# A change to a kernel

A Trainium2 kernel in raw Bass. Each change is traced through the code before it is run; then its result is given, and at the end why.

## The inputs

From the reference program:

~~~python
D_MODEL = 1024
BATCH = 1
SEQ = 512
DEPTH = 2
N_A_LAYERS = DEPTH // 2
N_B_LAYERS = DEPTH - N_A_LAYERS
Q_BLOCK = 128
NEG_INF = -1e30
NORM_EPS = 1e-6
NSA_HEADS = 16
NSA_GROUPS = 4
NSA_HPG = NSA_HEADS // NSA_GROUPS
NSA_DH = 64
CMP_BLOCK = 32
CMP_STRIDE = 16
CMP_HIDDEN = 256
SLC_BLOCK = 64
SLC_TOP = 16
WINDOW = 512
FORCE_SCORE = 1e4
NSA_IN_WIDTH = NSA_HEADS * NSA_DH + 6 * NSA_GROUPS * NSA_DH + 3 * NSA_HEADS
MLA_HEADS = 8
QK_NOPE = 128
QK_ROPE = 64
MLA_V = 128
Q_LORA = 384
KV_LORA = 256
ROPE_THETA = 10000.0
FFN_HIDDEN = -(-8 * D_MODEL // (3 * 256)) * 256
_gather_bg = jax.vmap(jax.vmap(lambda src, idx: src[idx]))
N_MIXERS = 2
N_GDN_LAYERS = (DEPTH + N_MIXERS - 1) // N_MIXERS
N_GLA_LAYERS = DEPTH // N_MIXERS
CHUNK = 64
CONV_K = 4
GDN_HEADS = 8
GDN_DK = 128
GDN_DV = 256
GDN_KEY = GDN_HEADS * GDN_DK
GDN_VAL = GDN_HEADS * GDN_DV
GDN_QKV = 2 * GDN_KEY + GDN_VAL
GDN_IN = GDN_QKV + GDN_VAL + 2 * GDN_HEADS
GLA_HEADS = 4
GLA_DK = 128
GLA_DV = 256
def setup_inputs(seed=0):
    out = dict(first_inputs(seed))
    for name, value in second_inputs(seed + 1).items():
        if name != "x":
            out[name + "_2"] = value
    return out
def setup_inputs(seed=0):
    import zlib
    import numpy as np
    out = dict(_drawn_inputs(seed))
    spreads = {}
    factors = {'a_attn_norm': 3.999,
     'a_q_norm': 8.0,
     'a_kcmp_norm': 8.0,
     'a_kslc_norm': 8.0,
     'a_kwin_norm': 8.0,
     'a_cmp_pos_k': 8.0,
     'a_cmp_pos_v': 5.612,
     'a_cmp_k_b1': 8.0,
     'a_cmp_v_b1': 8.0,
     'kv_norm': 8.0,
     'kv_c_norm': 8.0,
     'kv_k_norm': 8.0,
     'b_attn_norm': 8.0,
     'b_q_a_norm': 8.0,
     'b_q_norm': 8.0,
     'gdn_norm_w_2': 8.0,
     'gla_b_gk_2': 6.682,
     'gla_norm_w_2': 8.0}
    for name, (base, spread) in spreads.items():
        noise = np.random.default_rng([zlib.crc32(name.encode()), seed]).standard_normal(out[name].shape)
        drawn = base * np.exp(spread * noise) if base else spread * noise
        out[name] = jnp.asarray(drawn.astype(out[name].dtype))
    for name, factor in factors.items():
        out[name] = (out[name] * factor).astype(out[name].dtype)
    return out
~~~

## The kernel

This version passes the check below. Parts that the changes do not touch are left out, as marked.

~~~python
from contextlib import ExitStack
import numpy as np
import concourse.bass as bass
from concourse import mybir
P = 128
F32, F32R = mybir.dt.float32, mybir.dt.float32r
ALU = mybir.AluOpType
ACT = mybir.ActivationFunctionType
AX_X = mybir.AxisListType.X
T = 512
D = 1024
TT = T // P
DC = D // P
# ... lines 14 to 22 left out
QLC, KVC = Q_LORA // P, KV_LORA // P
FFN = 2816
FC = FFN // P
GDN_HEADS, GDN_DK, GDN_DV = 8, 128, 256
# ... lines 27 to 33 left out
def vec_layout():
    at = 0
    for name, n in [
# ... lines 37 to 41 left out
        ("conv", 32 * 4), ("a_log", GDN_HEADS), ("dt_bias", GDN_HEADS), ("gdn_norm", 2),
# ... lines 43 to 48 left out
class Steps:
    def __init__(self, eng, sem):
        self.eng, self.sem, self.base, self.k, self.i, self.per = eng, sem, 0, 0, None, 0
    def begin(self, i, per, first=0):
        self.start = self.base + self.k
        self.base, self.k, self.i, self.per = self.start - first * per, 0, i, per
# ... lines 55 to 71 left out
def build_in(nc, io, ctx):
# ... lines 73 to 80 left out
    def S(name):
        if name not in sems:
            sems[name] = nc.alloc_semaphore(name + half[0])
        return sems[name]
# ... lines 85 to 88 left out
    ident = sb("ident", P)
# ... lines 90 to 96 left out
    hi_ring = [ctx.enter_context(nc.sbuf_tensor(f"panel{s}_upper", [P, TILES, P], F32R)) for s in range(SLOTS)]
# ... lines 98 to 101 left out
    ps = ctx.enter_context(nc.psum_tensor("ps", [P, 8, 512], F32))
    carved = [0]
    def fresh(at=0):
# ... lines 105 to 107 left out
        at = carved[0]
# ... lines 109 to 169 left out
    def diagonals(out, values, n):
        v = values.rearrange("p (t a) -> p t a", a=1).broadcast_to([P, n, P])
        return nc.vector.tensor_tensor(out, spread4(ident[:, :], n), v, ALU.mult)
# ... lines 173 to 242 left out
        before = [u for u in range(w) if TURNS[u][2] == TURNS[w][2]]
# ... lines 244 to 281 left out
        pieces, at = [], 0
# ... lines 283 to 295 left out
    def sp_nsa(sp):
        first = flat2(ring[0][:, :, :])
        def piece(n):
            cols = slice(n * 2 * KV_COLS, (n + 1) * 2 * KV_COLS)
            sp.dma_start(first[:, cols], io["nsa_w"][0, :, cols]).then_inc(landed[0] if n == 3 else S(f"n_piece{n}_landed"), 16)
# ... lines 301 to 327 left out
    def pe_nsa(pe):
# ... lines 329 to 370 left out
        def turn_keys(p, t):
            await_staged(pe, (p, t))
            await_turn_bank(pe, (p, t))
            for g in range(GROUPS):
                last = nc.tensor.transpose(ps[:, turn_bank((p, t)), tok(g)], staging_of((p, t))[:, tok(g)], ident[:])
            turned(last)
        def turn_queries(p, hb):
            await_staged(pe, (p, hb))
            await_turn_bank(pe, (p, hb))
            for pair in range(2):
                for tt in range(2):
                    last = nc.tensor.transpose(ps[:, turn_bank((p, hb)), tok(2 * pair + tt)], staging_of((p, hb))[:, tok(2 * tt + pair)], ident[:])
# ... lines 383 to 403 left out
        def turn_kcmp():
            pe.wait_ge(S("n_kcmp_staged"), 1)
            await_turn_bank(pe, "kcmp")
            turned(nc.tensor.transpose(ps[:, turn_bank("kcmp"), 0:P], kcmp_st, ident[:]))
# ... lines 408 to 416 left out
        def turn_pc(g):
            pe.wait_ge(S("n_pc"), g + 1)
            await_turn_bank(pe, ("pc", g))
            for t in range(TT):
                last = nc.tensor.transpose(ps[:, turn_bank(("pc", g)), tok(t)], flat2(cmp_e[:, t * HPG:(t + 1) * HPG, :]), ident[:])
# ... lines 422 to 430 left out
        for t in range(TT):
            last = nc.tensor.transpose(ps[:, turn_bank("gates"), t * 48:(t + 1) * 48], gate_rows[:, tok(t)], ident[0:3 * HEADS, 0:3 * HEADS])
# ... lines 433 to 494 left out
        def turn(v):
# ... lines 496 to 500 left out
            for ab in range(2):
                for tile in range(TT):
                    last = nc.tensor.transpose(ps[:, 4 + ab, tok(tile)], prob[v % NB][:, ab, tok(tile)], ident[:])
# ... lines 504 to 577 left out
    def act_nsa(act):
# ... lines 579 to 582 left out
        def upper(p):
            slot, i = nsa_slot(p)
            act.wait_ge(landed[slot], (act_panels.done[slot] + i + 1) * 16)
            nc.scalar.copy(hi_ring[slot][:, :, :], ring[slot][:, :, :]).then_inc(S("n_upper"), 1)
# ... lines 587 to 636 left out
        upper(N_VC)
        upper(N_KSL)
# ... lines 639 to 641 left out
        upper(N_KW)
# ... lines 643 to 653 left out
        upper(N_VSL)
# ... lines 655 to 660 left out
        upper(N_VW)
# ... lines 662 to 667 left out
        upper(N_Q0)
# ... lines 669 to 685 left out
        upper(N_Q[1])
# ... lines 687 to 692 left out
        upper(N_Q[2])
        upper(N_Q[3])
# ... lines 695 to 727 left out
        for v in range(STEPS):
# ... lines 729 to 741 left out
            if v % 8 == 6 and v < 32:
                upper(N_OUT + v // 8)
        upper_o(NPAIR - 1)
        nsa_passed(act_panels)
    def dve_nsa(dve, link):
        first, first_hi, first_lo = [flat2(r[0][:, :, :]) for r in (ring, hi_ring, lo_ring)]
        for k in range(DC):
            if k % 2 == 0:
# ... lines 750 to 755 left out
                link(high(first_hi[:, cols], first[:, cols]))
                low(first_lo[:, cols], first[:, cols], first_hi[:, cols]).then_inc(S("n_piece_split"), 1)
# ... lines 758 to 1168 left out
    def pe_ffn(pe, f):
# ... lines 1170 to 1194 left out
        def first(b):
# ... lines 1196 to 1241 left out
        first(PLAIN_PANELS)
        second(PLAIN_PANELS)
        fifth(PLAIN_PANELS)
        for b in range(PLAIN_PANELS, FC - 1):
            sixth(b)
            first(b + 1)
# ... lines 1248 to 1625 left out
    def pe_mla(pe):
# ... lines 1627 to 1647 left out
        def turn_kv(t):
            pe.wait_ge(S("m_zkv_out"), t + 1)
            for c in range(KVC):
                last = nc.tensor.transpose(ps[:, 2 * t + 1, c * P:(c + 1) * P], zst[:, t, LQ + c * P:LQ + (c + 1) * P], ident[:])
            last.then_inc(S("m_kv_turned"), 1)
        def turn_q(t):
            pe.wait_ge(S("m_zq_out"), t + 1)
            for c in range(QLC):
                last = nc.tensor.transpose(ps[:, 2 * t, c * P:(c + 1) * P], zst[:, t, c * P:(c + 1) * P], ident[:])
# ... lines 1657 to 1660 left out
        def unit(n):
# ... lines 1662 to 1679 left out
            first, chunks = (QLC, KVC) if b < 4 else (0, QLC)
            for k in range(chunks):
                at = k * 1024 + b % 2 * T if b < 4 else k * T
                f = first + k
# ... lines 1684 to 1686 left out
        def turn_heads(m):
# ... lines 1688 to 1698 left out
            for h in range(TT):
                last = nc.tensor.transpose(ps[:, 2 * t, h * P:(h + 1) * P], staging[m % 4][:, h * P:(h + 1) * P], ident[:])
# ... lines 1701 to 1739 left out
        def turn(v):
# ... lines 1741 to 1747 left out
            for ab in range(2):
                for kt in range(t + 1):
                    last = nc.tensor.transpose(ps[:, 4 + ab, tokens(kt)], mprob[v % 3][:, ab, tokens(kt)], ident[:])
# ... lines 1751 to 1797 left out
    def act_mla(act):
        def upper(p):
            slot, i = mla_slot(p)
            act.wait_ge(landed[slot], (act_panels.done[slot] + i + 1) * 16)
            hi, w = flat2(hi_ring[slot][:, :, :]), flat2(ring[slot][:, :, :])
            for cols, gain in mla_pieces(p):
                last = nc.scalar.activation(hi[:, cols], w[:, cols], ACT.Copy, scale=gain)
            last.then_inc(S("m_upper"), 1)
# ... lines 1806 to 1808 left out
        upper(0)
        upper(1)
        for c in range(4):
            upper_x(c)
        upper(2)
        for c in range(4, DC):
            upper_x(c)
        upper(3)
        upper(P_K)
        upper(P_V)
# ... lines 1819 to 1860 left out
        for n in range(V_FIRST, QR_FIRST):
# ... lines 1862 to 1867 left out
            if n == V_FIRST:
                upper(P_QR)
            if n == V_FIRST + 4:
                upper(P_Q0)
# ... lines 1872 to 1876 left out
        for n in range(QR_FIRST, Q_FIRST):
            square(n, n - 2 * TT)
            if n == QR_FIRST:
                upper(P_Q1)
# ... lines 1881 to 1926 left out
        at = q_inv[:, :, b * TT:(b + 1) * TT]
# ... lines 1928 to 2141 left out
    VC = GDN_DV // P
# ... lines 2143 to 2154 left out
    conv = [take(T) for _ in range(4)]
    gate_s = take(TT, GDN_DV)
# ... lines 2157 to 2165 left out
    vb = take(TT, GDN_DV)
# ... lines 2167 to 2171 left out
    vnew = [take(GDN_DV) for _ in range(2)]
    state = take(GDN_DV)
    y = take(TT, GDN_DV)
    y_hi, y_lo = [take(VC, T, parts=True)[1] for _ in range(2)]
# ... lines 2176 to 2185 left out
    def o_tile(t, last=False):
        if last:
            return ps[:, (4, 5, 7, 0)[t], 0:GDN_DV]
        return ps[:, 4 + t % 2, t // 2 * GDN_DV:(t // 2 + 1) * GDN_DV]
# ... lines 2190 to 2224 left out
    def pe_gdn(pe):
# ... lines 2226 to 2237 left out
        def project(h, c, k0, k1, first=False, gated=False):
            slot, bank = c // 2 + 1, PROJ_BANK + c % 2
            if k0 == 0:
                if gated and c < 2:
                    pe.wait_ge(S("g_gate"), c + 1)
                elif c < 2 and not first:
                    pe.wait_ge(S("g_added"), (h - 1) * DC + DC - 1 + c)
                if c >= 2:
                    pe.wait_ge(S("g_conv"), h * 4 + c - 1)
            w_hi, w_lo = split_ready(pe, slot, h) if k0 == 0 and c % 2 == 0 else (hi_ring[slot], lo_ring[slot])
            for k in range(k0, k1):
                last = mm3(ps[:, bank, :], (w_hi[:, c % 2 * DC + k, :], w_lo[:, c % 2 * DC + k, :]), (h_hi[:, k, :], h_lo[:, k, :]),
                           k == 0, k == DC - 1)
            if k1 == DC:
                last.then_inc(used[slot] if c % 2 else S("g_proj"), 1)
        def project_gate(h, t, k0=0, k1=DC):
# ... lines 2254 to 2260 left out
            for k in range(k0, k1):
                last = mm3(ps[:, PROJ_BANK + pair, t % 2 * GDN_DV:(t % 2 + 1) * GDN_DV], (h_hi[:, k, tok], h_lo[:, k, tok]), (w_hi[:, k, :], w_lo[:, k, :]),
# ... lines 2263 to 2272 left out
        def output_side(n, a):
# ... lines 2274 to 2279 left out
            for e in range(VC):
                pe.wait_ge(S("g_ysplit"), (GH - 1) * VC + a * VC + e + 1)
                last = mm3(ps[:, PROJ_BANK + n, cols], (w_hi[:, e * DC + n, :], w_lo[:, e * DC + n, :]), (y_hi[:, e, cols], y_lo[:, e, cols]),
                           e == 0, e == VC - 1)
            if a:
                last.then_inc(S("g_out"), 1)
        def output(p, n0, n1):
            w_hi, w_lo = split_ready(pe, GOUT, p) if n0 == 0 else (hi_ring[GOUT], lo_ring[GOUT])
            for n in range(n0, n1):
                if n >= 2:
                    pe.wait_ge(S("g_added"), DC + p * DC + n - 1)
                else:
                    pe.wait_ge(S("g_gate"), (p + 1) * VC + n + 1)
                for e in range(VC):
                    pe.wait_ge(S("g_ysplit"), p * VC + e + 1)
                    last = mm3(ps[:, PROJ_BANK + n % 2, :], (w_hi[:, e * DC + n, :], w_lo[:, e * DC + n, :]), (y_hi[:, e, :], y_lo[:, e, :]),
                               e == 0, e == VC - 1)
                last.then_inc(used[GOUT] if n == DC - 1 else S("g_out"), 1)
        def chain(i, p, h):
            def first_fill(part):
                if h is None:
                    if part == 0:
                        output(p, 0, 1)
                elif p is None:
                    project_gate(i, 0, part * DC // 2, (part + 1) * DC // 2)
                else:
                    output(p, part, part + 1)
            def fill(place):
                if h is None:
                    if place < DC:
                        output(p, place, place + 1)
                    if place == DC + 1:
                        pe_ln_mean(pe, 0, GDN_MEAN_BANK)
                elif place < 4:
                    if p is None:
                        project_gate(i, place)
                    else:
                        output(p, 2 * place, 2 * place + 2)
# ... lines 2318 to 2323 stand in the diff
                last = mm(ps[:, 3, tok], conv[1][:, tok], conv[1][:, tok], start=True, stop=True)
            last.then_inc(S("g_kk"), 1)
            if p is not None:
                pe.wait_ge(S("g_ysplit"), p * VC + VC)
            for t in range(TT):
                last = nc.tensor.transpose(ps[:, 7, t * P:(t + 1) * P], conv[1][:, t * P:(t + 1) * P], ident[:])
            last.then_inc(S("g_kt"), 1)
            for t in range(TT):
                tok = slice(t * P, (t + 1) * P)
                last = mm(ps[:, 0, tok], conv[1][:, tok], conv[0][:, tok], start=True, stop=True)
            last.then_inc(S("g_qkT"), 1)
            first_fill(0)
            pe.wait_ge(S("g_q0"), i + 1)
            pe.wait_ge(S("g_decay"), i * 4 + 3)
            pe.sem_inc(S("waited_apart"))
            for t in range(TT):
                for r in halves:
                    last = mm(ps[r, 6, half_cols(t)], Qh[r, t, :], ident[r, r], start=True, stop=True)
            last.then_inc(S("g_m0T"), 1)
            first_fill(1)
            for l in range(1, LEVELS - 1):
                pe.wait_ge(S("g_inv"), i * LEVELS + l)
                if l == 2:
                    pe.wait_ge(S("g_kbeg"), i + 1)
                pe.sem_inc(S("waited_apart"))
                for t in range(TT):
                    for r in halves:
                        last = mm(ps[r, AU_BANK(l), half_cols(t)], A[r, t, r], Uh[r, t, :], start=True, stop=True)
                last.then_inc(S("g_au"), 1)
                if l > 1:
                    for t in range(TT):
# ... lines 2355 to 2367 stand in the diff
                else:
                    pe.wait_ge(S("g_x"), i * (LEVELS - 2) + l - 1)
                pe.wait_ge(S("g_q"), i * (LEVELS - 1) + l)
                pe.sem_inc(S("waited_apart"))
                for t in range(TT):
                    for r in halves:
# ... lines 2374 to 2379 stand in the diff
            for t in range(TT):
                last = mm(ps[first, 7, half_cols(t)], A[second, t, first], U[second, t, second], start=True, stop=True)
            last.then_inc(S("g_au"), 1)
            for t in range(TT):
                last = nc.tensor.transpose(ps[first, 3, half_cols(t)], U[first, t, first], ident[first, first])
            last.then_inc(S("g_xt"), 1)
            fill(2 * LEVELS - 3)
            pe.wait_ge(S("g_x"), (i + 1) * (LEVELS - 2))
            pe.wait_ge(S("g_q"), (i + 1) * (LEVELS - 1))
            pe.sem_inc(S("waited_apart"))
            for t in range(TT):
                last = mm(ps[first, 0, half_cols(t)], Xh[first, t, :], Qh[first, t, :], start=True, stop=True)
            last.then_inc(S("g_step"), 1)
            if h is not None:
                pe.wait_ge(S("g_vb"), i + 1)
                qk_sums(h)
            pe.wait_ge(S("g_inv"), i * LEVELS + LEVELS)
            for t in range(TT):
                last = mm(ps[:, 7, t * P:(t + 1) * P], kbeg[:, t, :], U[:, t, :], start=True, stop=True)
            last.then_inc(S("g_wT"), 1)
            pe.wait_ge(S("g_vb"), i + 1)
            for t in range(TT):
                bank = 3 if t % 2 == 0 else 6
                tok = slice(t * P, (t + 1) * P)
                last = mm(ps[:, bank, 0:GDN_DV], U[:, t, :], vb[:, t, :], start=True, stop=t == 0)
                if t == 1:
                    pe.wait_ge(S("g_nw"), i + 1)
                    pe.wait_ge(S("g_qd"), i + 1)
                if t:
                    pe.wait_ge(S("g_state"), i * (TT - 1) + t)
                    last = mm(ps[:, bank, 0:GDN_DV], nwT[:, t, :], state, start=False, stop=True)
                last.then_inc(S("g_v"), 1)
                if t:
                    if t >= 2:
                        pe.wait_ge(S("g_osum"), i * TT + t - 1)
                    mm(o_tile(t, h is None), gqd[:, tok], state, start=True, stop=False)
                if h is not None:
                    project_gate(h, 0, t and 2 + t, 3 + t)
                pe.wait_ge(S("g_vnew"), i * TT + t + 1)
                if t < TT - 1:
                    mm(ps[:, 0, 0:GDN_DV], kdec[:, t, :], vnew[t % 2], start=True, stop=True).then_inc(S("g_sk"), 1)
                if t == 0 and h is not None:
                    pe.wait_ge(S("g_var"), h + 1)
                mm(o_tile(t, h is None), qk[:, t, :], vnew[t % 2], start=t == 0, stop=True).then_inc(S("g_o"), 1)
            if h is not None:
                project_gate(h, 0, 6, DC)
                project_gate(h, 1)
                row_decays(h)
            for t in range(TT):
                pe.wait_ge(S("g_yset"), i * TT + (t // 2 * 2 + 2 if h is None else t + 1))
                for e in range(VC):
                    last = nc.tensor.transpose(y_turned(e, t // 2)[:, t % 2 * P:(t % 2 + 1) * P] if h is None else ps[:, YT_BANK[e], t * P:(t + 1) * P],
                                               y[:, t, e * P:(e + 1) * P], ident[:])
                if h is None and t == 1:
                    last.then_inc(S("g_yT"), 1)
            last.then_inc(S("g_yT"), 1)
            if h is not None:
                project_gate(h, 2)
                project_gate(h, 3)
# ... lines 2439 to 2447 stand in the diff
        with pe.Fori(1, GH - 1) as i:
            chain(i, i - 1, i + 1)
        chain(GH - 1, GH - 2, None)
        for a in range(2):
            for n in range(2):
                output_side(n, a)
        output(GH - 1, 2, DC)
        pe_panels.passed(range(SLOTS), GH)
        pe_splits.passed(range(SLOTS), GH)
    def col_all(kind):
        return cols[:, :, :].rearrange("p h (k t) -> p k t h", k=NCOL)[:, kind, :, :]
    def act_gdn(act):
        def convolved(h, n):
            act.wait_ge(S("g_conv"), h * 4 + n + 1)
            nc.scalar.activation(conv[n], conv[n], ACT.Silu).then_inc(S("g_silu"), 1)
        def gate(h, pair):
            if pair:
                panel_done(act, act_panels, 3, h)
            else:
                act.wait_ge(S("g_projg"), h + 1)
            nc.scalar.activation(gate_s[:, 2 * pair:2 * pair + 2, :], ps[:, PROJ_BANK + pair, :].rearrange("p (t e) -> p t e", t=2), ACT.Silu).then_inc(S("g_gate"), 1)
        def upper(slot, h):
            act.wait_ge(landed[slot], (h + act_panels.done[slot] + 1) * 16)
            nc.scalar.copy(flat2(hi_ring[slot][:, :, :]), flat2(ring[slot][:, :, :])).then_inc(S(f"g_high{slot}"), 1)
        def scale_x():
            for c in range(DC):
                nc.scalar.activation(xT[:, c, :], xT[:, c, :], ACT.Copy, scale=DEEP_ALPHA).then_inc(S("g_xscaled"), 1)
        def squares(h):
            act.wait_ge(S("g_silu"), h * 4 + 2)
            for n in range(2):
                nc.scalar.activation(g_sq[:, n, :], conv[n], ACT.Square).then_inc(S("g_sq"), 1)
        def norms(h):
            act.wait_ge(S("g_var"), h + 1)
            nc.scalar.activation(g_n2, g_rs[:, TT:2 * TT], ACT.Ln).then_inc(S("g_ln"), 1)
        def decays(h):
            act.wait_ge(S("g_diff"), h + 1)
            nc.scalar.activation(decay[:, :, :], decay[:, :, :], ACT.Exp, scale=-1.0).then_inc(S("g_decay"), 1)
            nc.scalar.activation(decayT[:, :, :], decayT[:, :, :], ACT.Exp).then_inc(S("g_decay"), 1)
            nc.scalar.activation(row_decay, ps[:, 6, :], ACT.Exp).then_inc(S("g_decay"), 1)
            nc.scalar.activation(hexp[:, :, :], hlog[:, 0:2, :], ACT.Exp).then_inc(S("g_decay"), 1)
        def chain(i, h, first=False):
            act.wait_ge(S("g_kt"), i + 1)
            act.wait_ge(S("g_beg"), i + 1)
            for t in range(TT):
# ... lines 2492 to 2505 stand in the diff
                act.wait_ge(S("g_xt"), i * (LEVELS - 2) + l - 1)
                nc.scalar.copy(Xh[r, :, :], ps[r, 3, 0:TT * HALF].rearrange("p (t c) -> p t c", t=TT)).then_inc(S("g_x"), 1)
                if first and l < 4:
                    gate(i, l - 2)
                if h is not None:
                    if l < 4:
                        upper(l, h)
                    if 4 <= l < 6:
# ... lines 2514 to 2519 stand in the diff
            else:
                act.wait_ge(landed[GOUT], (i + act_panels.done[GOUT] + 1) * 16)
                act_out_means(act, GOUT)
            act.wait_ge(S("g_wT"), i + 1)
            nc.scalar.activation(nwT[:, :, :], ps[:, 7, :].rearrange("p (t c) -> p t c", t=TT), ACT.Copy, scale=-1.0).then_inc(S("g_nw"), 1)
            if h is not None:
                convolved(h, 3)
                norms(h)
            else:
                act_out_upper(act, 0, GOUT, "g_out_upper")
            def root(a):
                act.wait_ge(S("g_ovar"), i + a + 1)
                nc.scalar.activation(o_rs[:, 2 * a:2 * a + 2], o_rs[:, 2 * a:2 * a + 2], ACT.Sqrt).then_inc(S("g_ostd"), 1)
            def y_upper(a):
                act.wait_ge(S("g_yT"), i + a + 1)
                for e in range(VC):
                    nc.scalar.activation(y_hi[:, e, a * 2 * P:(a + 1) * 2 * P], y_turned(e, a), ACT.Copy, scale=V("gdn_norm", e)).then_inc(S("g_yupper"), 1)
            for t in range(TT):
                act.wait_ge(S("g_o"), i * TT + t + 1)
                nc.scalar.activation(y[:, t, :], o_tile(t, h is None), ACT.Square, accum_out=o_ss[:, t:t + 1]).then_inc(S("g_osum"), 1)
                if h is None and t == 1:
                    root(0)
            if h is None:
                y_upper(0)
                root(1)
                y_upper(1)
                nc.scalar.activation(ln_b0_scaled, V("ln_b0", 0, DC), ACT.Copy, scale=DEEP_ALPHA).then_inc(S("ln0_bias_scaled"), 1)
                act.wait_ge(landed[1], (act_panels.done[1] + GH + 1) * 16)
                nc.scalar.copy(flat2(hi_ring[1][:, :, :]), flat2(ring[1][:, :, :])).then_inc(S("l_first_upper"), 1)
                return
            act.wait_ge(S("g_ovar"), i + 1)
            nc.scalar.activation(o_rs, o_rs, ACT.Sqrt).then_inc(S("g_ostd"), 1)
            act.wait_ge(S("g_yT"), i + 1)
            for e in range(VC):
                nc.scalar.activation(y_hi[:, e, :], ps[:, YT_BANK[e], :], ACT.Copy, scale=V("gdn_norm", e)).then_inc(S("g_yupper"), 1)
            decays(h)
            gate(h, 0)
            gate(h, 1)
        convolved(0, 0)
        convolved(0, 1)
        squares(0)
        act.wait_ge(S("g_z"), 1)
        nc.scalar.activation(z_e[:, :, :], z_n[:, :, :], ACT.Exp).then_inc(S("g_ze"), 1)
        nc.scalar.activation(exp_a[:, :], V("a_log", 0, GH), ACT.Exp).then_inc(S("g_ze"), 1)
        act.wait_ge(S("g_ze"), 1)
        nc.scalar.activation(z_l[:, :, :], z_e[:, :, :], ACT.Ln, bias=1.0).then_inc(S("g_zl"), 1)
        norms(0)
        act.wait_ge(S("g_cum_cols"), 1)
        nc.scalar.activation(col_all(LAST), ps[:, 7, 0:TT * GH].rearrange("p (t h) -> p t h", t=TT), ACT.Exp).then_inc(S("g_col_exp"), 1)
# ... lines 2569 to 2575 stand in the diff
        chain(GH - 1, None)
        act_panels.passed(range(SLOTS), GH)
    def dve_gdn(dve, link):
        def lower(slot, h):
            dve.wait_ge(S(f"g_high{slot}"), h + (slot == GOUT))
            low(lo_ring[slot][:, :, :], ring[slot][:, :, :], hi_ring[slot][:, :, :]).then_inc(split[slot], 1)
        def lower_out_quarter(n):
            dve.wait_ge(S("g_out_upper"), n // 2 + 1)
            dve_out_lower(slice(n * 4, n * 4 + 4), n // 2, GOUT).then_inc(split[GOUT] if n == 3 else S("g_out_lower"), 1)
        def centre(c):
            dve_ln_centre(dve, 0, GDN_MEAN_BANK, c)
        for _ in range(DC):
            dve.sem_inc(S("g_added"))
        def conv_taps(h):
            if not isinstance(h, int) or h:
                dve.wait_ge(S("g_conv"), h * 4)
            link(nc.vector.tensor_copy(hconv[:, :, :].rearrange("p a b -> p (a b)"), vec[:, bass.ds(h * 16 + VEC["conv"][0], 16)]))
        def convolve(h, n):
            if n % 2:
                panel_done(dve, dve_panels, n // 2 + 1, h)
            else:
                dve.wait_ge(S("g_proj"), h * 2 + n // 2 + 1)
            src = ps[:, PROJ_BANK + n % 2, :]
            link(nc.vector.tensor_scalar(conv[n], src, hconv[:, n, 3:4], None, ALU.mult))
            for back in range(1, 4):
                last = nc.vector.scalar_tensor_tensor(conv[n][:, back:T], src[:, 0:T - back], hconv[:, n, 3 - back:4 - back], conv[n][:, back:T], ALU.mult, ALU.add)
                if back < 3:
                    link(last)
            last.then_inc(S("g_conv"), 1)
        def columns_of(h):
            link(nc.vector.tensor_copy(hcol[:, :, :], cols[:, bass.ds(h, 1), :].rearrange("p a (k t) -> p (a k) t", k=NCOL)))
# ... lines 2607 to 2631 left out
        first, second = halves
# ... lines 2633 to 2638 left out
        def chain(i, p, h):
# ... lines 2640 to 2643 left out
                        dve_ln_total(dve, 0, place, "g_added", (GH - 1) * DC)
                    elif place > DC + 1:
                        centre(place - DC - 2)
                elif p is not None and place < 4:
                    add(p, 2 * place)
                    add(p, 2 * place + 1)
            def out_var(a):
                t = slice(2 * a, 2 * a + 2)
                dve.wait_ge(S("g_osum"), i * TT + t.stop)
                dve.wait_ge(S("g_oeps"), i + 1)
                nc.vector.scalar_tensor_tensor(o_rs[:, t], o_ss[:, t], 1.0 / GDN_DV, o_eps[:, t], ALU.mult, ALU.add).then_inc(S("g_ovar"), 1)
            def out_y(a):
                dve.wait_ge(S("g_ostd"), i + a + 1)
                link(nc.vector.reciprocal(o_rs[:, 2 * a:2 * a + 2], o_rs[:, 2 * a:2 * a + 2]))
                for t in (2 * a, 2 * a + 1):
                    nc.vector.scalar_tensor_tensor(y[:, t, :], o_tile(t, True), o_rs[:, t:t + 1], gate_s[:, t, :], ALU.mult, ALU.mult).then_inc(S("g_yset"), 1)
            def out_split(a):
                cols = slice(a * 2 * P, (a + 1) * 2 * P)
                for e in range(VC):
                    dve.wait_ge(S("g_yupper"), i * VC + a * VC + e + 1)
                    nc.vector.scalar_tensor_tensor(y_lo[:, e, cols], y_turned(e, a), V("gdn_norm", e), y_hi[:, e, cols].bitcast(F32), ALU.mult, ALU.subtract)                        .then_inc(S("g_ysplit"), 1)
            def between(l):
                if l == 2:
                    dve.wait_ge(S("g_decay"), i * 4 + 3)
                    nc.vector.tensor_tensor(gqd, conv[0], row_decay, ALU.mult).then_inc(S("g_qd"), 1)
                if h is not None:
                    if 3 <= l < 6:
                        if l == 3:
                            dve.wait_ge(S("g_qd"), i + 1)
                        convolve(h, l - 3)
                    if l < 4:
                        lower(l, h)
                    if l == 5:
                        lower(GOUT, i)
            if h is not None:
                conv_taps(h)
            dve.wait_ge(S("g_kk"), i + 1)
            dve.wait_ge(S("g_decay"), i * 4 + 1)
            for t in range(TT):
                last = nc.vector.scalar_tensor_tensor(A[:, t, :], ps[:, 3, t * P:(t + 1) * P], col(BETA, t), decay[:, t, :], ALU.mult, ALU.mult)
            link(last)
            for r in halves:
                last = nc.vector.tensor_tensor(Qh[r, :, :], A[r, :, r], over_tiles(level_mask[:, 0, :])[r, :, :], ALU.mult)
            last.then_inc(S("g_q0"), 1)
            dve.wait_ge(S("g_q0"), i + 1)
            nc.vector.tensor_tensor(Xh[:, :, :], over_tiles(eye_halves), Qh[:, :, :], ALU.subtract)
            dve.wait_ge(S("g_qkT"), i + 1)
            dve.wait_ge(S("g_decay"), i * 4 + 4)
            nc.vector.tensor_tensor(hbeg, hcol[:, BETA, :], hexp[:, 0, :], ALU.mult).then_inc(S("g_beg"), 1)
# ... lines 2693 to 2698 stand in the diff
                if l < LEVELS - 1:
                    nc.vector.tensor_tensor(Qh[:, :, :], by_half(AU_BANK(l)), over_tiles(level_mask[:, l, :]), ALU.mult).then_inc(S("g_q"), 1)
                else:
                    nc.vector.tensor_scalar(Qh[first, :, :], by_half(7)[first, :, :], -1.0, None, ALU.mult).then_inc(S("g_q"), 1)
                adds(2 * l - 1)
                dve.wait_ge(S("g_step"), i * (LEVELS - 1) + l)
                if l < LEVELS - 2:
                    last = nc.vector.tensor_tensor(Uh[:, :, :], Uh[:, :, :], by_half(0), ALU.add)
                elif l == LEVELS - 2:
                    for r in halves:
                        last = nc.vector.tensor_tensor(U[r, :, r], Uh[r, :, :], by_half(0)[r, :, :], ALU.add)
                else:
                    last = nc.vector.tensor_copy(U[first, :, second], by_half(0)[first, :, :])
                last.then_inc(S("g_inv"), 1)
                adds(2 * l)
                if l < LEVELS - 1:
                    between(l)
            if h is not None:
                convolve(h, 3)
                variances(h)
            for t in range(TT):
                dve.wait_ge(S("g_v"), i * TT + t + 1)
                nc.vector.tensor_copy(vnew[t % 2], ps[:, 3 if t % 2 == 0 else 6, 0:GDN_DV]).then_inc(S("g_vnew"), 1)
                if t == 2 and h is None:
                    out_var(0)
                if t < TT - 1:
                    dve.wait_ge(S("g_sk"), i * (TT - 1) + t + 1)
                    if t == 0:
                        last = nc.vector.tensor_copy(state, ps[:, 0, 0:GDN_DV])
                    else:
                        last = nc.vector.scalar_tensor_tensor(state, state, col(LAST, t), ps[:, 0, 0:GDN_DV], ALU.mult, ALU.add)
# ... lines 2730 to 2743 left out
                out_split(0)
                centre(6)
                out_split(1)
                return
            columns_of(h)
            dve.wait_ge(S("g_osum"), i * TT + TT)
            dve.wait_ge(S("g_oeps"), i + 1)
            nc.vector.scalar_tensor_tensor(o_rs, o_ss, 1.0 / GDN_DV, o_eps, ALU.mult, ALU.add).then_inc(S("g_ovar"), 1)
            dve.wait_ge(S("g_ostd"), i + 1)
            link(nc.vector.reciprocal(o_rs, o_rs))
            for t in range(TT):
                nc.vector.scalar_tensor_tensor(y[:, t, :], o_tile(t), o_rs[:, t:t + 1], gate_s[:, t, :], ALU.mult, ALU.mult).then_inc(S("g_yset"), 1)
            output_eps(h)
            log_decays(h)
            for e in range(VC):
                dve.wait_ge(S("g_yupper"), i * VC + e + 1)
                nc.vector.scalar_tensor_tensor(y_lo[:, e, :], ps[:, YT_BANK[e], :], V("gdn_norm", e), y_hi[:, e, :].bitcast(F32), ALU.mult, ALU.subtract)\
                    .then_inc(S("g_ysplit"), 1)
        split_panel(dve, link, 2, 0)
        link(nc.vector.memset(U[second, :, first], 0.0))
        conv_taps(0)
        split_panel(dve, link, 3, 0)
        convolve(0, 0)
        convolve(0, 1)
        dve.wait_ge(S("g_ba"), 1)
        link(nc.vector.tensor_copy(ba[:, :, :], ps[:, 0, 0:TT * 2 * GH].rearrange("p (t n) -> p t n", t=TT)))
        link(nc.vector.tensor_tensor(z_a[:, :, :], ba[:, :, GH:2 * GH], over_tiles(V("dt_bias", 0, GH)), ALU.add))
        link(nc.vector.tensor_scalar(z_n[:, :, :], z_a[:, :, :], -1.0, None, ALU.mult))
        nc.vector.tensor_tensor(z_n[:, :, :], z_a[:, :, :], z_n[:, :, :], ALU.min).then_inc(S("g_z"), 1)
        dve.wait_ge(S("g_zl"), 1)
# ... lines 2774 to 2792 stand in the diff
            link.begin(i, 18, 1)
            chain(i, i - 1, i + 1)
        link.end(GH - 2)
        chain(GH - 1, GH - 2, None)
        for n in range(DC):
            dve.wait_ge(S("ln_centred"), n + 1)
            add(GH - 1, n)
            dve_ln_pair(dve, 0, n)
        dve_panels.passed(range(SLOTS), GH)
    diag_hi, diag_lo, ones_parts = h_lo[:, 0, :], h_lo[:, 1, :], h_lo[:, 2, 0:P]
    column_hi, column_lo = h_lo[:, 3, 0:TT], h_lo[:, 3, TT:2 * TT]
    def act_ln(act, j, bias, added, base, parts=None):
        for c in range(DC):
            act.wait_ge(S(added), base + c + 1)
            nc.scalar.activation(hT[:, c, :], xT[:, c, :], ACT.Square).then_inc(S("ln_squared"), 1)
        act.wait_ge(S("ln_var"), j + 1)
        nc.scalar.activation(ln_std, ln_std, ACT.Sqrt).then_inc(S("ln_std"), 1)
        act.wait_ge(S("ln_columns"), j + 1)
        for t in range(TT):
            last = nc.scalar.activation(diag_lo[:, t * P:(t + 1) * P], ident[:, :], ACT.Copy, scale=column_lo[:, t:t + 1].bitcast(F32))
        last.then_inc(S("ln_diag_lower"), 1)
        for c in range(DC):
            act.wait_ge(S("ln_scaled"), j * DC + c + 1)
            if parts:
                nc.scalar.activation(h_hi[:, c, :], xT[:, c, :], ACT.Identity, bias=V(bias, c)).then_inc(S(parts), 1)
            else:
                nc.scalar.activation(xT[:, c, :], xT[:, c, :], ACT.Identity, bias=V(bias, c)).then_inc(S("ln_done"), 1)
    def pe_ln_mean(pe, j, bank):
        pe.wait_ge(S("ln_total"), (j + 1) * (DC - 1))
        mm(ps[:, bank, :], mean_of[:], ln_total, start=True, stop=True).then_inc(S("ln_mean"), 1)
# ... lines 2823 to 2917 left out
    l_yhi, l_ylo = [take(VC, T, parts=True)[1] for _ in range(2)]
# ... lines 2919 to 2952 left out
    def pe_gla(pe):
# ... lines 2954 to 2976 left out
        def project(h, c, k0, k1):
            if k0 == 0:
                if h == 1:
                    pe.wait_ge(S("l_gate"), c + 1)
                else:
                    pe.wait_ge(S("l_added"), (h - 2) * DC + DC - 1 + c)
            w_hi, w_lo = split_ready(pe, 1, h) if k0 == 0 and c == 0 else (hi_ring[1], lo_ring[1])
            for k in range(k0, k1):
                last = mm3(ps[:, PROJ_BANK + c, :], (w_hi[:, c * DC + k, :], w_lo[:, c * DC + k, :]), (h_hi[:, k, :], h_lo[:, k, :]), k == 0, k == DC - 1)
            if k1 == DC:
                last.then_inc(used[1] if c else S("l_proj"), 1)
# ... lines 2988 to 3016 left out
        def output_side(n, a):
# ... lines 3018 to 3021 left out
            for e in range(VC):
                pe.wait_ge(S("l_ysplit"), (LH - 1) * VC + a * VC + e + 1)
                last = mm3(ps[:, PROJ_BANK + n, cols], (w_hi[:, e * DC + n, :], w_lo[:, e * DC + n, :]), (l_yhi[:, e, cols], l_ylo[:, e, cols]),
                           e == 0, e == VC - 1)
            if a:
                last.then_inc(S("l_out"), 1)
        def output(p, n0, n1):
            slot, at = out_panel(p)
            w_hi, w_lo = split_ready(pe, slot, at) if n0 == 0 else (hi_ring[slot], lo_ring[slot])
            for n in range(n0, n1):
# ... lines 3032 to 3035 left out
                else:
                    pe.wait_ge(S("l_gate"), (p + 1) * VC + n + 1)
                for e in range(VC):
                    pe.wait_ge(S("l_ysplit"), p * VC + e + 1)
                    last = mm3(ps[:, PROJ_BANK + n % 2, :], (w_hi[:, e * DC + n, :], w_lo[:, e * DC + n, :]), (l_yhi[:, e, :], l_ylo[:, e, :]),
                               e == 0, e == VC - 1)
                last.then_inc(used[slot] if n == DC - 1 else S("l_out"), 1)
        def chain(i, p, h):
            def fill(place):
# ... lines 3045 to 3048 left out
                elif place >= TT:
                    c, half = divmod(place - TT, 2)
                    project(h, c, half * DC // 2, (half + 1) * DC // 2)
# ... lines 3052 to 3077 left out
            for t in range(TT):
                last = nc.tensor.transpose(ps[:, 7, l_tok(t)], l_kd[:, l_tok(t)], ident[:])
# ... lines 3080 to 3105 left out
            for t in range(TT):
                pe.wait_ge(S("l_yset"), i * TT + t + 1)
                for e in range(VC):
                    last = nc.tensor.transpose(turned(e, t // 2)[:, l_tok(t % 2)] if h is None else ps[:, TURNED[e], l_tok(t)],
                                               l_y[:, t, e * P:(e + 1) * P], ident[:])
# ... lines 3111 to 3137 left out
    def act_gla(act):
        def save_q(h, first=False):
            if not first:
# ... lines 3141 to 3146 left out
        def upper(slot, h):
            act.wait_ge(landed[slot], (h + act_panels.done[slot] + 1) * 16)
            nc.scalar.copy(flat2(hi_ring[slot][:, :, :]), flat2(ring[slot][:, :, :])).then_inc(S(f"l_high{slot}"), 1)
# ... lines 3150 to 3180 left out
        def chain(i, h):
            first = i == 0
            for l in range(2, LEVELS):
                level_exp(i, l)
                if first:
                    if l in (2, 4):
                        upper(l // 2, h)
# ... lines 3188 to 3195 left out
                    if l == 6:
                        soften(3)
                        upper(3, h)
                        act.wait_ge(S("l_gate"), 2)
                        nc.scalar.activation(l_gate[:, :, :], l_gate[:, :, :], ACT.Silu).then_inc(S("l_gate0"), 1)
                elif h is not None and l in (4, 6):
                    upper(l // 2, h)
# ... lines 3203 to 3220 left out
            if h is not None:
                upper(*out_panel(i))
# ... lines 3223 to 3232 left out
            if h is None:
                for a in range(2):
                    act.wait_ge(S("l_yT"), i + a + 1)
                    for e in range(VC):
# ... lines 3237 to 3240 left out
            if first:
# ... lines 3242 to 3244 left out
            for e in range(VC):
                nc.scalar.activation(l_yhi[:, e, :], ps[:, TURNED[e], :], ACT.Copy, scale=V("gla_norm", e)).then_inc(S("l_yupper"), 1)
            if h < LH - 1:
                upper(1, h + 1)
# ... lines 3249 to 3259 left out
        save_q(0, first=True)
# ... lines 3261 to 3277 left out
    def dve_gla(dve, link):
# ... lines 3279 to 3287 left out
        for at in (head0, others):
# ... lines 3289 to 3324 left out
        def chain(i, p, h):
# ... lines 3326 to 3368 left out
            def out_split(a):
                cols = slice(a * 2 * P, (a + 1) * 2 * P)
                for e in range(VC):
                    dve.wait_ge(S("l_yupper"), i * VC + a * VC + e + 1)
# ... lines 3373 to 3431 left out
            for e in range(VC):
                dve.wait_ge(S("l_yupper"), i * VC + e + 1)
# ... lines 3434 to 3460 left out
    with nc.Block() as block:
# ... lines 3462 to 3469 left out
        def _(act):
            act.dma_start(vec[:, :], io["vec"]).then_inc(S("vec_landed"), 16)
            act.dma_start(ident[:, :], io["c_ident"]).then_inc(S("const_landed"), 16)
# ... lines 3473 to 3579 left out
    before = p[:, None] <= p[None, :]
# ... lines 3581 to 3593 left out
def pack(a):
# ... lines 3595 to 3630 left out
    for h in range(GDN_HEADS):
        key, v, gate = h * P, 2048 + h * GDN_DV, 4096 + h * GDN_DV
        for c0, c1 in ((key, 1024 + key), (v, v + P)):
            panels.append(np.concatenate([chunk(c0), chunk(c1)], 1).reshape(P, PANEL))
        panels.append(tile_rows(w[:, gate:gate + GDN_DV]).reshape(P, PANEL))
# ... lines 3636 to 3638 left out
    conv = a["gdn_conv_w_2"][0].reshape(4, 32, P).transpose(2, 1, 0)
    conv = np.concatenate([conv[:, [h, 8 + h, 16 + 2 * h, 17 + 2 * h]].reshape(P, 16) for h in range(GDN_HEADS)], 1)
# ... lines 3641 to 3656 left out
    vec = {
# ... lines 3658 to 3663 left out
        "conv": conv,
# ... lines 3665 to 3680 left out
~~~

## The check

Each version is built for the chip and then run in the instruction-level simulator with its race detector on. The run must end, and the outputs must be finite and agree with the reference within bounds. A version can fail by a data race, a semaphore race, a deadlock, NaN or inf, wrong values, a read of memory that it has not written, or a refusal by the build. The simulator fills memory that was never written with NaN and refuses most reads of bytes that still belong to an earlier tile.

## Change 1, to the kernel above

~~~diff
--- before.py
+++ after.py
@@ -2318,6 +2318,13 @@
                 else:
                     c, half = divmod(place - 4, 2)
                     project(h, c, half * DC // 2, (half + 1) * DC // 2, gated=p is None)
+            def turn_v():
+                pe.wait_ge(S("g_silu"), i * 4 + 4)
+                for t in range(TT):
+                    for c in range(VC):
+                        at = (t % 2) * GDN_DV + c * P
+                        last = nc.tensor.transpose(ps[:, 4 + t // 2, at:at + P], conv[2 + c][:, t * P:(t + 1) * P], ident[:])
+                last.then_inc(S("g_vt"), 1)
             pe.wait_ge(S("g_silu"), i * 4 + 2)
             for t in range(TT):
                 tok = slice(t * P, (t + 1) * P)
@@ -2355,13 +2362,8 @@
                         for r in halves:
                             last = mm(ps[r, 3, half_cols(t)], Uh[r, t, :], ident[r, r], start=True, stop=True)
                     last.then_inc(S("g_xt"), 1)
-                if l == 1:
-                    pe.wait_ge(S("g_silu"), i * 4 + 4)
-                    for t in range(TT):
-                        for c in range(VC):
-                            at = (t % 2) * GDN_DV + c * P
-                            last = nc.tensor.transpose(ps[:, 4 + t // 2, at:at + P], conv[2 + c][:, t * P:(t + 1) * P], ident[:])
-                    last.then_inc(S("g_vt"), 1)
+                if l == 1 and p is not None:
+                    turn_v()
                 fill(2 * l - 1)
                 if l == 1:
                     pe.wait_ge(S("g_qk_done"), i + 1)
@@ -2374,6 +2376,8 @@
                         last = mm(ps[r, 0, half_cols(t)], Xh[r, t, :], Qh[r, t, :], start=True, stop=True)
                 last.then_inc(S("g_step"), 1)
                 fill(2 * l)
+                if l == 1 and p is None:
+                    turn_v()
             first, second = halves
             pe.wait_ge(S("g_inv"), i * LEVELS + LEVELS - 1)
             pe.sem_inc(S("waited_apart"))
@@ -2439,9 +2443,10 @@
         project(0, 0, DC - 1, DC, first=True)
         project(0, 1, 0, DC, first=True)
         beta_alpha()
-        project(0, 2, 0, DC, first=True)
+        project(0, 2, 0, DC // 2, first=True)
         qk_sums(0)
         cumulate()
+        project(0, 2, DC // 2, DC, first=True)
         project(0, 3, 0, DC, first=True)
         row_decays(0)
         chain(0, None, 1)
@@ -2492,14 +2497,15 @@
                 nc.scalar.activation(kbeg[:, t, :], ps[:, 7, t * P:(t + 1) * P], ACT.Copy, scale=hbeg[:, t:t + 1])
                 last = nc.scalar.activation(kdec[:, t, :], ps[:, 7, t * P:(t + 1) * P], ACT.Copy, scale=hexp[:, 1, t:t + 1])
             last.then_inc(S("g_kbeg"), 1)
+            if first:
+                convolved(i, 3)
+                upper(1, h)
             act.wait_ge(S("g_vt"), i + 1)
             for t in range(TT):
                 at = (t % 2) * GDN_DV
                 last = nc.scalar.activation(vb[:, t, :], ps[:, 4 + t // 2, at:at + GDN_DV], ACT.Copy, scale=col(BETA, t))
             last.then_inc(S("g_vb"), 1)
-            if first:
-                scale_x()
-            if h is not None:
+            if h is not None and not first:
                 upper(1, h)
             for l in range(2, LEVELS):
                 r = halves[0] if l == LEVELS - 1 else slice(0, P)
@@ -2514,6 +2520,8 @@
                         convolved(h, l - 4)
                     if l == 4:
                         upper(GOUT, i)
+                if first and l == 3:
+                    scale_x()
             if h is not None:
                 squares(h)
                 convolved(h, 2)
@@ -2569,7 +2577,6 @@
         nc.scalar.activation(col_all(BETA), ba[:, :, 0:GH], ACT.Sigmoid).then_inc(S("g_col_exp"), 1)
         convolved(0, 2)
         decays(0)
-        convolved(0, 3)
         chain(0, 1, first=True)
         with act.Fori(1, GH - 1) as i:
             chain(i, i + 1)
@@ -2693,6 +2700,8 @@
             nc.vector.tensor_tensor(qk[:, :, :], by_tile(0), decayT[:, :, :], ALU.mult).then_inc(S("g_qk_done"), 1)
             dve.wait_ge(S("g_m0T"), i + 1)
             nc.vector.tensor_tensor(Uh[:, :, :], over_tiles(eye_halves), by_half(6), ALU.subtract).then_inc(S("g_inv"), 1)
+            if p is None:
+                convolve(i, 3)
             adds(0)
             for l in range(1, LEVELS):
                 dve.wait_ge(S("g_au"), i * (LEVELS - 1) + l)
@@ -2774,19 +2783,18 @@
         link(nc.vector.scalar_tensor_tensor(z_n[:, :, :], z_a[:, :, :], 0.0, z_l[:, :, :], ALU.max, ALU.add))
         dve.wait_ge(S("g_ze"), 2)
         nc.vector.scalar_tensor_tensor(z_e[:, :, :], z_n[:, :, :], -1.0, over_tiles(exp_a[:, :]), ALU.mult, ALU.mult).then_inc(S("g_g"), 1)
-        convolve(0, 2)
         dve.wait_ge(S("g_g"), 1)
         nc.vector.tensor_copy(col_all(G), z_e[:, :, :])
         variances(0)
         dve.wait_ge(S("g_cum"), 1)
         link(nc.vector.tensor_copy(col_all(GC), ps[:, 5, 0:TT * GH].rearrange("p (t h) -> p t h", t=TT)))
         nc.vector.tensor_tensor(col_all(KDEC), ps[:, 7, 0:TT * GH].rearrange("p (t h) -> p t h", t=TT), col_all(GC), ALU.subtract).then_inc(S("g_cum_cols"), 1)
+        convolve(0, 2)
         dve.wait_ge(S("g_col_exp"), 2)
         columns_of(0)
         dve.wait_ge(S("g_var"), 1)
         output_eps(0)
         log_decays(0)
-        convolve(0, 3)
         chain(0, None, 1)
         dve.wait_ge(S("g_xscaled"), DC)
         with dve.Fori(1, GH - 1) as i:
~~~

### Trace

1. The hunks, in diff order.
 - PE `chain`: new helper `turn_v()`; it waits `g_silu` ≥ i*4+4, transposes `conv[2]`, `conv[3]` into banks 4 and 5, and increments `g_vt`.
 - PE level loop: the inline block at l == 1 becomes `turn_v()` for `p is not None`.
 - PE level loop end: for `p is None`, `turn_v()` runs after `fill(2)`.
 - PE prologue: `project(0, 2, …)` is cut in two halves around `qk_sums(0)` and `cumulate()`; bank `PROJ_BANK`, slot 2.
 - ACT `chain`: for `first`, `convolved(i, 3)` and `upper(1, h)` come before the `g_vt` wait; `scale_x()` leaves this place.
 - ACT levels: `scale_x()` at l == 3 (`xT`, `g_xscaled`).
 - ACT prologue: `convolved(0, 3)` removed.
 - DVE `chain`: `convolve(i, 3)` after `Uh` is set, for `p is None` (`conv[3]`, `hconv`, bank `PROJ_BANK + 1`, `g_conv`).
 - DVE prologue: `convolve(0, 2)` moves below `g_cum_cols`; `convolve(0, 3)` removed.

2. PE, `turn_v` placement for i = 0. Does moving it after `fill(2)` leave someone waiting for `g_vt` too early? ACT waits `g_vt` ≥ 1 before `vb`, then enters l = 2, where it waits `g_xt` ≥ 1. PE emits that `g_xt` at l = 2, after `turn_v()`. Before `turn_v()`, PE at l = 1 waits on `g_inv`, `g_qk_done` and `g_q`, which come from DVE, not from ACT's `vb`. The order closes on the PE and ACT side, provided DVE moves.

3. PE, the wait inside `turn_v`: `g_silu` ≥ 4 at i = 0. The increments come from ACT: `convolved(0, 0)`, `(0, 1)`, `(0, 2)` give 3, and the fourth now comes from `convolved(i, 3)` in ACT `chain(0, 1, first=True)`. That helper opens with `act.wait_ge(S("g_conv"), h * 4 + n + 1)`, here 4. So ACT, and through it PE, needs the fourth `g_conv`. Nothing in ACT before it waits on `g_vt`: `g_kt` ≥ 1 and `g_beg` ≥ 1 come first. The chain rests on DVE reaching `g_conv` = 4.

4. PE prologue halves. With k0 = 0, k1 = 4: the wait is `g_conv` ≥ 1, `split_ready` for slot 2 is taken, and start is set at k == 0. With k0 = 4, k1 = 8: the accumulation continues and `k1 == DC` increments `S("g_proj")` to 2, as the whole call did. Could the interleaved work clear the accumulation's bits? The Trainium skill's PSUM page says a first matmul clears bits over its own bank and quadrants only. The body of `qk_sums`, the body of `cumulate` and the value of `PROJ_BANK` are left out, though DVE reads the cumulated results from banks 5 and 7. This stays open, without evidence of a clash.

5. DVE prologue after the change, with `g_conv` counted. `convolve(0, 0)` makes it 1 and `convolve(0, 1)` makes it 2. The moved `convolve(0, 2)` makes it 3, after `g_cum_cols`; its wait is `g_proj` ≥ 0*2+1+1 = 2. PE reaches that after `cumulate()`; DVE supplies what PE may want before then (`g_g`). Then come `columns_of(0)`, `output_eps(0)` and `log_decays(0)`. `convolve(0, 3)` is gone here, so DVE enters `chain(0, None, 1)` with `g_conv` = 3, where it formerly was 4.

6. Does anything at the head of DVE `chain` rely on the fourth increment? With i = 0, p = None, h = 1 the unchanged lines after the helpers are:
 `if h is not None:` / `conv_taps(h)` / `dve.wait_ge(S("g_kk"), i + 1)`.
 `conv_taps` is:
 `if not isinstance(h, int) or h:` / `dve.wait_ge(S("g_conv"), h * 4)`.
 Here h = 1 is an int and nonzero, so the wait is `g_conv` ≥ 4. The value is 3.

7. Who could make it 4? The printed increment of `g_conv` is the last instruction of `convolve`, on DVE. The call with n = 3 for head 0 is now the added `if p is None: convolve(i, 3)`, which stands after the `g_m0T` wait and after `Uh`, well below `conv_taps(1)` in the same DVE stream. The other convolves in this chain, `convolve(h, l - 3)` and `convolve(h, 3)`, are later still. A wait on an engine's own stream holds back everything behind it, so the increment is never issued.
 Was `conv_taps(h)` moved by the diff? The hunk headers read `-2569 +2577` with one line removed (net 7 afterwards) and then `-2693 +2700`, also 7; no line between them changed. The wait remains, and DVE stops there for ever.

8. What hangs with it. ACT reaches `chain(0, 1, first=True)` and waits `g_beg` ≥ 1, which DVE issues after the stuck point. PE issues `g_kk`, `g_kt` and `g_qkT`, then waits `g_q0` ≥ 1, also from DVE. No engine can free DVE. This does not depend on timing.

9. Were the wait absent, `conv_taps(1)` would still overwrite `hconv` with head 1's taps, the slice at `h * 16`, before `convolve(0, 3)` read head 0's taps. That would be wrong values, but it sits behind the hang. The wait guards exactly this buffer.

10. Remaining places. `convolve(0, 3)` reads bank `PROJ_BANK + 1`, which `project_gate(0, 2)` in `fill(2)` overwrites; its waits are left out, so nothing is claimed. `upper(1, 1)` moved earlier still waits `landed[1]` and does not need `g_vt`. `scale_x()` at l == 3 still precedes the DVE wait `g_xscaled` ≥ DC, which stands after DVE `chain(0, None, 1)`; it closes. Operands keep the engines and memories they had, so no new legality question arises.

11. Weighing: the certain fault on every schedule is DVE waiting for `g_conv` ≥ 4 in `conv_taps(1)` ahead of its own fourth increment. It is met at the head of the first chain, before any output or wrong tap is consumed. The forecast is a deadlock.

Verdict before the run: it deadlocks (chance of passing: 2 in 100).

### Result

The version deadlocked.

~~~text
DeadlockException: Deadlock detected!
simulate(): machine quiescent with 18 timeline(s) still parked — deadlock:
  core 0 I-14904: parked on SemWait { wait: SyncWait { sync_type: semaphore, id: 129, ant_name: Some("g_beg_second"), wait_mode: sem_ge_imm, wait_value: Some(1), wait_reg: None }, receive_overhead_ns: 8 }
  core 0 I-15639: parked on SemWait { wait: SyncWait { sync_type: semaphore, id: 116, ant_name: Some("g_conv_second"), wait_mode: sem_ge_imm, wait_value: Some(4), wait_reg: None }, receive_overhead_ns: 7 }
[cut]
~~~

## Trying a fix

Steps 6 and 7 found it: the cut message shows `g_conv_second` parked at 4, the wait of `conv_taps(1)`, and `g_beg_second` at 1 behind it. Head 1's taps must load after `convolve(0, 3)`, which, as step 9 notes, still reads `hconv`.

~~~diff
--- before.py
+++ after.py
@@ -2683,5 +2683,5 @@
                     if l == 5:
                         lower(GOUT, i)
-            if h is not None:
+            if h is not None and p is not None:
                 conv_taps(h)
             dve.wait_ge(S("g_kk"), i + 1)
@@ -2703,4 +2703,5 @@
             if p is None:
                 convolve(i, 3)
+                conv_taps(h)
             adds(0)
             for l in range(1, LEVELS):
~~~

In the first chain the fourth `g_conv` increment now precedes the wait for 4, and `hconv` is refilled before `convolve(1, 0)` at l == 3. Later chains keep their order, and the count of `link` calls stays the same. The moved read of bank `PROJ_BANK + 1` precedes the `g_q` increment that PE awaits before `fill(2)`. Left-out waits in `project_gate` and the bank of `qk_sums` are the remaining risk, so a pass is likely. Chance of passing: 87 in 100.

The patched version passed the check.

The pass confirms the cause and the new place of `conv_taps(1)`; it was simulated and not run on a chip. The patch cures the fault: the wait stays, and head 0's taps are read before `hconv` is refilled. It keeps every hunk of change 1 and gives up only the tap load at the head of the first chain. The forecast's doubts about left-out waits did not show in this run.

## Why change 1 failed

The rule is the code's program order: an engine's wait holds back all that stands behind it on that engine, so an increment placed below the wait in the same stream cannot satisfy it. Before the change, the prologue's `convolve(0, 3)` gave the fourth increment ahead of `conv_taps(1)`. A chip would hang too: the Trainium skill's page on debugging hangs lists unsatisfiable semaphore waits as a cause (not run).

The trace in hindsight. Steps 5 to 7 decided it, and they hold. Step 8's `g_beg` wait is the other parked wait that the cut message shows. Step 9's overwritten `hconv` is a fault only if the wait were dropped; the patched version keeps both the wait and the read-before-overwrite order. Step 4's doubt rested on the left-out bodies of `qk_sums` and `cumulate`; the patched version keeps that placement and passes the simulator. Step 10's bank doubt is narrower than it seemed: PE awaits `g_q` before `fill(2)`, and DVE issues that increment after `convolve(0, 3)`.

To carry over. When a producing call is moved later in an engine's stream, recount its semaphore at every wait the same engine meets before the new place, including waits inside helpers called for the next iteration. Recount it also at the waits of other engines whose increments the path to the new place needs.
